# A change to a kernel

A Trainium2 kernel in raw Bass. Each change is traced through the code before it is run; then its result is given, and at the end why.

## The inputs

From the reference program:

~~~python
D_MODEL = 2048
BATCH = 1
SEQ = 256
DEPTH = 2
N_A_LAYERS = DEPTH // 2
N_B_LAYERS = DEPTH - N_A_LAYERS
SSM_WIDTH = D_MODEL // 2
SSM_GROUP = 16
SSM_GROUPS = SSM_WIDTH // SSM_GROUP
SSM_STATE = 64
DT_MIN = 0.001
DT_MAX = 0.1
N_HEADS = 16
HEAD_DIM = 128
N_KV_HEADS = 4
HEADS_PER_KV = N_HEADS // N_KV_HEADS
ATTN_WIDTH = N_HEADS * HEAD_DIM
KV_WIDTH = N_KV_HEADS * HEAD_DIM
N_BRANCH = 3
CMP_BLOCK = 32
CMP_STRIDE = 16
SEL_BLOCK = 64
N_SELECT = 16
WINDOW = 512
Q_BLOCK = 64
B_IN_WIDTH = ATTN_WIDTH * (1 + N_BRANCH) + N_BRANCH * N_HEADS
LN_EPS = 1e-5
DEEPNORM_ALPHA = (2 * DEPTH) ** 0.25
DEEPNORM_BETA = (8 * DEPTH) ** -0.25
MASK_VALUE = -1e30
FORCE_SCORE = 1e6
DEPTH_2 = 1
DIFF_WIDTH = D_MODEL // 2
SB_WIDTH = D_MODEL - DIFF_WIDTH
DIFF_QK_DIM = 64
DIFF_V_DIM = 2 * DIFF_QK_DIM
DIFF_HEADS = DIFF_WIDTH // DIFF_V_DIM
SB_HEAD_DIM = 128
SB_HEADS = SB_WIDTH // SB_HEAD_DIM
D_FF = 4 * D_MODEL
ROPE_THETA = 500000.0
ROPE_FRACTION_DEN = 4
BLOCK_Q = 128
def setup_inputs(seed=0):
    out = dict(first_inputs(seed))
    for name, value in second_inputs(seed + 1).items():
        if name != "x":
            out[name + "_2"] = value
    return out
def setup_inputs(seed=0):
    import zlib
    import numpy as np
    out = dict(_drawn_inputs(seed))
    spreads = {}
    factors = {'a_lam_re': 64.0,
     'a_b_re': 3.596,
     'a_b_im': 3.661,
     'a_c_re': 3.674,
     'a_c_im': 3.496,
     'a_b_glu': 38.178,
     'cmp_pos_k': 61.542,
     'cmp_pos_v': 8.0,
     'lambda_q1_2': 8.0,
     'lambda_k1_2': 8.0}
    for name, (base, spread) in spreads.items():
        noise = np.random.default_rng([zlib.crc32(name.encode()), seed]).standard_normal(out[name].shape)
        drawn = base * np.exp(spread * noise) if base else spread * noise
        out[name] = jnp.asarray(drawn.astype(out[name].dtype))
    for name, factor in factors.items():
        out[name] = (out[name] * factor).astype(out[name].dtype)
    return out
~~~

## The kernel

This version passes the check below. Parts that the changes do not touch are left out, as marked.

~~~python
import math
import numpy as np
import concourse.bass as bass
from concourse import mybir
F32 = mybir.dt.float32
F32R = mybir.dt.float32r
ALU = mybir.AluOpType
ACT = mybir.ActivationFunctionType
AX_X = mybir.AxisListType.X
P = 128
TOK = 256
NT = TOK // P
DM = 2048
KT = DM // P
COLS = 512
SLOTS = 8
SPLIT = 4
# ... lines 18 to 20 left out
CB = SSM_W // P
# ... lines 22 to 25 left out
NCMP, CSTRIDE, CBLOCK = 15, 16, 32
# ... lines 27 to 39 left out
PARAM_DMAS = 7
GROUP_STEPS, QUARTER_STEPS = 62, 8
U_AIN, U_GLU, U_AOUT, U_KV, U_NSA = 0, 4, 5, 7, 14
U_BOUT, U_QKV, U_WOUT, U_MLP = 30, 34, 46, 50
G_AIN, G_GLU, G_AOUT, G_KV, G_NSA = 0, 4, 6, 10, 16
# ... lines 45 to 51 stand in the diff
GLU_ORDER = [(0, 0), (0, 1), (0, 2), (1, 0), (1, 1), (0, 3), (1, 2), (1, 3)]
KINDS = [[2, 0, 1, 3, 4, 5], [0, 1, 2, 3, 4, 5]]
NATURAL = [0, 1, 2, 3, 4, None, None, None, 5, 6, 7] + [None] * 5
SQUARED = [None, 0, 1, 2, 3, None, None, None, 4, 5, 6, 7] + [None] * 4
ROTARY_AT = [(2, 1), (2, 3), (3, 1), (3, 6), (7, 3), (7, 7), (8, 3), (8, 5)]
# ... lines 57 to 59 left out
class Steps:
    def __init__(self, eng, sem):
        self.eng, self.sem, self.base, self.n = eng, sem, 0, 0
    def inc(self, ins):
        ins.then_inc(self.sem, 1)
        self.n += 1
        return self.base + self.n
    def wait(self, value=None):
        self.eng.wait_ge(self.sem, self.base + self.n if value is None else value)
    def link(self, ins):
        self.inc(ins)
        self.wait()
# ... lines 72 to 107 left out
def build(nc, ins, out):
# ... lines 109 to 114 left out
    def sem(name):
        return ctx.enter_context(nc.semaphore(name))
    K1 = 1024
    RAW = at("raw", [P, SLOTS, 2, COLS], F32, base)
    WHL = at("w_high_low", [P, 2, SPLIT, 2, COLS], F32R, base + 32 * K1)
    WH, WL = (WHL[:, part, :, :, :] for part in range(2))
    XX = at("x_high_low", [P, KT, 2, TOK], F32R, base + 64 * K1)
    XH, XL = (XX[:, :, part, :] for part in range(2))
    X = at("x_rows", [P, NT, DM], F32, base + 96 * K1)
    HH = at("h_high", [P, KT, TOK], F32R, base + 112 * K1)
    HL = at("h_low", [P, KT, TOK], F32R, base + 128 * K1)
# ... lines 126 to 139 left out
    PR = small("param_rows", [P, 2, P])
    PT = small("param_cols", [P, 2, P])
# ... lines 142 to 151 left out
    RSTD = small("rstd", [P, 8])
    MHALF = small("minus_half", [P, 8])
    TINY = small("tiny", [P, 2])
    MS = small("mean_squares", [P, 8])
    HNC = small("head_gains", [P, 2])
# ... lines 157 to 181 left out
    core = region(112 * K1, 144 * K1)
# ... lines 183 to 186 left out
    BB = core("b_powers", [P, 2, QST, PH, 2, 16])
# ... lines 188 to 198 left out
    KVC = at("kv_cmp", [P, 2, 2, CSTRIDE, TOK // CSTRIDE, 2, KVH], F32R, base + 112 * K1)
# ... lines 200 to 219 left out
    HN = at("normed_rows", [P, NT, DM], F32, base + 173 * K1)
# ... lines 221 to 236 left out
    SM = att("head_small", [P, 2, 24])
# ... lines 238 to 243 left out
    SUM = mlp("hidden_sums", [P, 2, COLS])
    HID = mlp("hidden_tmp", [P, 2, COLS])
    GF = mlp("last_gain", [P, DM])
    ACC = [ctx.enter_context(nc.psum_tensor(f"acc{i}", [P, NT, COLS], F32)) for i in range(2)]
    BANKS = [ctx.enter_context(nc.psum_tensor(f"banks{i}", [P, 2, COLS], F32)) for i in range(2)]
    BK = [BANKS[i // 2][:, i % 2, :] for i in range(4)]
    PAIRS = ACC + BANKS
    raw_in = [sem(f"raw_in{i}") for i in range(SLOTS)]
    hi_ready = sem("hi_ready")
    lo_ready = sem("lo_ready")
    slot_used = sem("slot_used")
    acc_free = sem("acc_free")
    act_part = sem("act_part")
    h_ready = sem("h_ready")
    tr_full = sem("tr_full")
    tr_tmp = sem("tr_tmp")
    split_done = sem("split_done")
# ... lines 261 to 266 stand in the diff
    params_full, params_done = sem("params_full"), sem("params_done")
    rows_ready = sem("rows_ready")
    tile_full, tile_rows = sem("tile_full"), sem("tile_rows")
    out_ready = sem("out_ready")
    stored = sem("stored")
# ... lines 272 to 299 left out
    ms_rows, rstd_rows = sem("ms_rows"), sem("rstd_rows")
# ... lines 301 to 306 left out
    last_gained, last_scaled = sem("last_gained"), sem("last_scaled")
    def rows_cols(w, row0, col0):
        return w[bass.ds(row0, 2 * P), bass.ds(col0, COLS)].rearrange("(k p) n -> p k n", p=P)
    A_IN, A_GLU, A_OUT, KV_W = ins["a_w_in"][0], ins["a_w_glu"][0], ins["a_w_out"][0], ins["kv_w"]
# ... lines 311 to 313 left out
    C_FILL, Q_FILL = 0, 2
# ... lines 315 to 328 left out
    def _(sp):
        def slot(unit, s, src, view=None):
            if isinstance(unit, int) and unit == U_AIN + 1:
                sp.wait_ge(slot_used, s + 1)
            elif not isinstance(unit, int) or unit > 0:
                sp.wait_ge(lo_ready, unit * SLOTS - SLOTS + s + 1)
            dst = RAW[:, s, :, :] if view is None else view
            sp.dma_start(dst, src).then_inc(raw_in[s], 16)
        def unit_wide(unit, w, col0, row0=0):
            for s in range(SLOTS):
                slot(unit, s, rows_cols(w, row0 + 2 * P * s, col0))
        def unit_half(unit, w, col0):
            for s in range(SLOTS):
                slot(unit, s, rows_cols(w, 2 * P * (s % 4), col0 + COLS * (s // 4)))
        x_in = ins["x"][0].rearrange("(t p) d -> p t d", p=P)
        sp.dma_start(CST[:, 0:CONST_FIRST], ins["consts"][:, 0:CONST_FIRST]).then_inc(const_in, 16)
# ... lines 345 to 352 stand in the diff
        for i, name in enumerate(("a_b_re", "a_b_im")):
            sp.dma_start(BN[:, i, :, :], ins[name][0].rearrange("(s w) p c -> (w p) s c", w=2)).then_inc(bc_in, 16)
        for i, name in enumerate(("a_c_re", "a_c_im")):
            sp.dma_start(CN[:, i, :, :], ins[name][0].rearrange("(k r) c p -> (r c) k p", r=8)).then_inc(bc_in, 16)
        def u_phases(q):
            sp.wait_ge(acc_free, q // 2 + 1)
            if q >= 2:
                sp.wait_ge(ring_full, bu_fill(q - 2, 1) + 1)
            else:
                sp.wait_ge(ring_read, C_FILL + 2)
            for k in range(PH):
                for s4 in range(4):
                    dst = UP[q % 2].rearrange("p (b s) n -> p b s n", b=2)[32 * k:32 * k + 32, :, s4, :]
                    sp.dma_start(dst, UT[32 * s4:32 * s4 + 32, 2 * q:2 * q + 2, PH - 1 - k, :]).then_inc(u_in[q - 1], 16)
        for u in range(1, 4):
            for s in range(SLOTS):
                slot(U_AIN + u, s, rows_cols(A_IN, 2 * P * s, COLS * u))
                if s == 4 and u == 1:
                    sp.dma_start(CST[:, CONST_FIRST:], ins["consts"][:, CONST_FIRST:]).then_inc(const_rest, 16)
# ... lines 372 to 379 left out
        sp.wait_ge(slot_used, SLOTS * (U_GLU + 1))
        sp.dma_start(X[:, :, :], x_in).then_inc(x_loaded, 16)
# ... lines 382 to 403 left out
        for n in range(12):
            half, place = divmod(n, 6)
            unit_wide(U_QKV + n, QKV_W, 1024 * KINDS[half][place] + COLS * half)
        for n, (c, k) in enumerate(OUT_ORDER):
            slot(U_WOUT + n // SLOTS, n % SLOTS, rows_cols(OUT_W, 2 * P * k, COLS * c))
        with sp.Fori(0, 4) as q:
            for j in range(4):
# ... lines 411 to 426 stand in the diff
                first, last = start and j == 0, stop and j == 1
                for n, (xa, wa) in enumerate(((xh, WH), (xh, WL), (xl, WH))):
# ... lines 429 to 435 stand in the diff
                                                    wa[:, k, j, m * P:(m + 1) * P], xa[:, kt + j, :],
                                                    start=first and n == 0 and m % 2 == 0, stop=last and n == 2,
                                                    skip_group_check=True)
            ins_.then_inc(slot_used, 1)
        def gemm(unit, group, mode, xh=XH, xl=XL, ready=None, extras=None, s0=0, s1=SLOTS, kt0=0, parity=None):
            g2 = group if parity is None else parity
            if group >= 2:
                pe.wait_ge(acc_free, group - 1)
# ... lines 444 to 449 left out
        def wide(unit, free, pairs, ready=None, extras=None):
            for s in range(SLOTS):
# ... lines 452 to 455 left out
                for m in range(4):
                    if s == 0 and m % 2 == 0:
                        pe.wait_ge(acc_free, free[m // 2])
                    both = PAIRS[pairs[m // 2]][:, m % 2, :]
                    for j in range(2):
                        nc.tensor.matmul(both, WH[:, k, j, m * P:(m + 1) * P], XX[:, 2 * s + j, :, :].rearrange("p c t -> p (c t)"),
                                         start=s == 0 and j == 0, stop=False, skip_group_check=True)
                    for j in range(2):
                        ins_ = nc.tensor.matmul(both[:, 0:TOK], WL[:, k, j, m * P:(m + 1) * P], XH[:, 2 * s + j, :],
                                                start=False, stop=s == SLOTS - 1 and j == 1, skip_group_check=True)
# ... lines 466 to 474 stand in the diff
                        kt = kt0 + 2 * (s - SPLIT) + j
# ... lines 476 to 482 stand in the diff
                    ins_.then_inc(tile_full, 1)
        def tile_there(first, t, s):
            for m, (t_, k0, width) in enumerate(PORTIONS):
                if t_ == t and k0 == 2 * s:
                    pe.wait_ge(split_done, first + m + 1)
        def by_tile(unit, group, t, s, first):
            k = s % SPLIT
# ... lines 490 to 496 left out
            if t:
                ins_.then_inc(slot_used, 1)
        def tile_turn(first, n, rows=0):
# ... lines 500 to 502 left out
            pe.wait_ge(tile_rows, rows + 4 * t + b + 1)
# ... lines 504 to 506 left out
        def keep_busy(group, n):
            pe.wait_ge(acc_free, group - 1)
# ... lines 509 to 513 left out
        def transposes(first, rows, ready=None, i0=0, i1=8):
            for i in range(i0, i1):
                n = first + i
                if ready is not None:
                    ready(i)
                if i >= 4:
                    pe.wait_ge(tr_tmp, n - 3)
                for j in range(2):
                    for t in range(NT):
                        kt = 2 * i + j
                        ins_ = nc.tensor.transpose(BK[i % 4][:, (j * NT + t) * P:(j * NT + t + 1) * P],
                                                   rows[:, t, kt * P:(kt + 1) * P], ID)
                ins_.then_inc(tr_full, 1)
        def x_turn(piece):
# ... lines 528 to 539 stand in the diff
                                            skip_group_check=True)
            ins_.then_inc(slot_used, 1)
        pe.wait_ge(warm_zero, 1)
# ... lines 543 to 549 stand in the diff
                pe.wait_ge(ssm_in, 48)
            else:
                pe.wait_ge(params_in, 16 * PARAM_DMAS)
            nc.tensor.transpose(ACC[1][:, n, 0:P], PR[:, 1 - n, :], ID).then_inc(params_full, 1)
        def ring(f):
# ... lines 555 to 557 left out
        def c_turn(n):
            bank = ring(C_FILL + n)
            if n == 0:
                pe.wait_ge(bc_in, 64)
                pe.wait_ge(params_done, 2)
                pe.wait_ge(tr_tmp, TR_X + 8)
# ... lines 564 to 570 left out
        def b_turn(q):
            pe.wait_ge(bb_spread, q + 1)
            for n in range(4):
                bank = ring(b_fill(q, n))
                for j in range(4):
                    rows = BB[:, j % 2, 2 * n + j // 2, :, :, :].rearrange("p k w c -> p (k w c)")
                    ins_ = nc.tensor.transpose(bank[:, j * P:(j + 1) * P], rows, ID)
                ins_.then_inc(ring_full, 1)
        def u_turn():
            bank = ring(u_fill())
            pe.wait_ge(acc_free, 1)
# ... lines 582 to 587 left out
        def bu(q):
# ... lines 589 to 593 left out
            for ri in range(2):
                bank = ring(bu_fill(q, ri))
# ... lines 596 to 599 left out
        def taps(q):
            pe.wait_ge(cx_first, q + 1)
            pe.wait_ge(cx_spread, q + 1)
            bank = ring(tap_fill(q))
            for cb in range(2):
                for s4 in range(4):
                    st = 4 * cb + s4
                    for ri in range(2):
                        cols = BB[:, ri, st, 0, :, :].rearrange("p w c -> p (w c)")
# ... lines 609 to 627 left out
        def y(q):
            pe.wait_ge(hs_ready, q + 1)
            y_ = BK[3].rearrange("p (b t) -> p b t", b=2)
            for cb in range(2):
                for i in range(PH):
                    for ri in range(2):
                        for s4 in range(4):
                            st = 4 * cb + s4
                            late = i < PH - 1
                            ins_ = nc.tensor.matmul(y_[32 * s4:32 * s4 + 32, cb, i * NB + late:(i + 1) * NB],
                                                    CX[q % 2][:, i + 1 if late else 0, ri, st, :, :].rearrange("p w c -> p (w c)"),
                                                    H[:, ri, st, 0:NB - late], start=False, stop=ri == 1, skip_group_check=True)
# ... lines 640 to 645 stand in the diff
                x_turn(2)
            if tau == 3:
                x_turn(3)
            if tau == 7:
                c_turn(0)
# ... lines 651 to 735 left out
        for n in range(SLOTS):
# ... lines 737 to 741 left out
            for i8 in range(8):
                i = 8 * s4 + i8
                half, i16 = divmod(i, CSTRIDE)
                rows = KVC[:, kv_, half, i16, half:half + NCMP, :, :].rearrange("p n s h -> p (n s h)")
# ... lines 746 to 771 left out
        for kt in range(KT):
# ... lines 773 to 899 left out
        def head_turn(order, turned):
            pe.wait_ge(on_dve, order + 1)
            bank = BK[3] if order % 8 < 4 else BK[2]
# ... lines 903 to 917 left out
        def sb_sums(n):
# ... lines 919 to 923 left out
            nc.tensor.matmul(BK[1][:, P:TOK], const("ones"), c[:, TOK:384], start=False, stop=True,
                             skip_group_check=True).then_inc(sb_summed, 1)
# ... lines 926 to 961 left out
        def residual_turns(chunk):
            pe.wait_ge(acc_free, G_WOUT + chunk + 1)
            for i in (2 * chunk, 2 * chunk + 1):
                if i >= 4:
                    pe.wait_ge(split_done, TR_H2 + i - 3)
                for j in range(2):
                    for t in range(NT):
                        kt = 2 * i + j
# ... lines 970 to 973 left out
        for n, (c, k) in enumerate(OUT_ORDER):
            if k == 0:
                pe.wait_ge(acc_free, G_WOUT + c - 1)
# ... lines 977 to 985 left out
        def quarter(q, first, last):
            g0 = q * 8 + G_MLP
            for j in range(4):
                wide(q * 8 + (U_MLP + j), (g0 - 1, g0) if j == 0 else (g0 + (j - 1), g0 + (j - 1)), (0, 1) if j % 2 == 0 else (2, 3),
                     ready=split_ready(TR_H2) if first and j == 0 else None,
                     extras=(lambda s: residual_turns(3) if s == 0 else None) if first and j == 0 else None)
            for j in range(4):
                pe.wait_ge(acc_free, g0 + (3 if j < 2 else 4))
                apart = last and j == 3
# ... lines 995 to 1003 stand in the diff
    @block.scalar
    def _(act):
        seen = [WHOLE]
        def high(base_, n=1):
            for _ in range(n):
# ... lines 1009 to 1011 left out
                act.wait_ge(raw_in[s], base_ * 2 + 16 * (p // SLOTS + 1))
                if not isinstance(base_, int) or base_ + p >= SPLIT:
                    act.wait_ge(slot_used, base_ + (p - SPLIT + 1))
                first_one = isinstance(base_, int) and base_ + p == WHOLE
                nc.scalar.activation(WH[:, s % SPLIT, :, :], RAW[:, s, :, :], ACT.Copy).then_inc(hi_ready, WHOLE + 1 if first_one else 1)
        def unit(base_=0, first=None, extras=None, ticks=SLOTS):
# ... lines 1018 to 1021 left out
                if extras is not None:
                    extras(s)
        def done(ticks, base_=0):
            act.wait_ge(slot_used, base_ + ticks)
        def squares(c):
            cols = slice(c * COLS, (c + 1) * COLS)
# ... lines 1028 to 1033 stand in the diff
                (PR[96:128, 1, :], ins["cmp_pos_v"])]
        for dst, src in rows:
            act.dma_start(dst, src).then_inc(ssm_in, 16)
        def params_copy(n, i):
            act.wait_ge(params_full, n)
            nc.scalar.activation(PT[:, i, :], ACC[1][:, n - 1, 0:P], ACT.Copy).then_inc(params_done, 1)
        def x_cols(i0, i1):
            for i in range(i0, i1):
                act.wait_ge(tr_full, TR_X + i + 1)
                for j in range(2):
                    kt = 2 * i + j
                    ins_ = nc.scalar.activation(XF[kt // 8][:, kt % 8, :].rearrange("p (i n) -> p i n", i=PH),
                                                phases(BK[i % 4][:, j * TOK:(j + 1) * TOK]), ACT.Copy)
                ins_.then_inc(tr_tmp, 1)
        def rounded(i0, i1):
# ... lines 1049 to 1055 stand in the diff
        def c_copy(n):
            bank = filled(C_FILL + n)
            for ri in range(2):
                ins_ = nc.scalar.activation(CC[:, ri, 16 * n:16 * n + 16, :].rearrange("p s c -> p (s c)"),
                                            bank[:, 256 * ri:256 * ri + 256], ACT.Copy, scale=-1.0 if ri else 1.0)
# ... lines 1061 to 1089 left out
        def b_copy(q):
            for n in range(4):
                bank = filled(b_fill(q, n))
# ... lines 1093 to 1095 left out
        def u_turned():
            bank = filled(u_fill())
            nc.scalar.activation(UP[0][:, :, :].rearrange("p s n -> p (s n)"), bank[:, :], ACT.Copy).then_inc(ring_read, 1)
        def bu_copy(q):
            if q:
                act.wait_ge(inputs_read, q)
            for ri in range(2):
                bank = filled(bu_fill(q, ri))
                nc.scalar.activation(BU[:, ri, :, :].rearrange("p s n -> p (s n)"), bank[:, :], ACT.Copy).then_inc(ring_read, 1)
        def taps_copy(q):
            bank = filled(tap_fill(q))
# ... lines 1107 to 1121 left out
        def decay(q):
            if q:
                act.wait_ge(scanned, q)
            nc.scalar.activation(DECAY[:, :, 1:NB], SP[:, 6, 8 * q:8 * q + 8].unsqueeze(2).to_broadcast([P, QST, NB - 1]),
                                 ACT.Copy).then_inc(decay_ready, 1)
        def u_copy(au):
            done(SLOTS * (au + 1))
            if au == 0:
                act.wait_ge(split_done, TR_X + 8)
            for b in range(2):
                ins_ = nc.scalar.activation(UT[:, 4 * au + 2 * b:4 * au + 2 * b + 2, :, :].rearrange("p m i n -> p (m i n)"),
                                            ACC[au][:, b, :], ACT.Copy)
            ins_.then_inc(acc_free, 1)
        def z_epilogue(zu):
            for b in range(2):
                if b == 0:
                    done(SLOTS * (zu + 3))
                nc.scalar.activation(ZT[:, 4 * zu + 2 * b:4 * zu + 2 * b + 2, :].rearrange("p m t -> p (m t)"),
                                     ACC[zu][:, b, :], ACT.Tanh, scale=0.5).then_inc(act_part, 1)
        def gelu(q):
            act.wait_ge(y_full, q + 1)
# ... lines 1143 to 1148 stand in the diff
                x_cols(2, 4)
                params_copy(2, 0)
                rounded(0, 2)
            if tau == 1:
                act.wait_ge(tab_dve, 1)
                nc.scalar.activation(SP[:, 1, :], SP[:, 3, :], ACT.Exp)
                nc.scalar.activation(SP[:, 6, :], SP[:, 3, :], ACT.Exp, scale=float(PH)).then_inc(tab_act, 1)
            if tau == 2:
                act.wait_ge(tab_dve, 2)
                nc.scalar.activation(SP[:, 4:6, :], SP[:, 4:6, :], ACT.Sin, scale=SINK).then_inc(tab_act, 1)
# ... lines 1159 to 1172 left out
            if tau == 5:
                act.wait_ge(tab_dve, 3)
                nc.scalar.activation(BASE[:, :, :, :], BASE[:, :, :, :], ACT.Sin, scale=SINK).then_inc(tab_act, 1)
# ... lines 1176 to 1234 left out
        for tau in range(4 * SLOTS):
# ... lines 1236 to 1257 left out
        def tile_turned(first, m, row, gain, bias):
# ... lines 1259 to 1262 left out
            for kt in range(k0, k0 + width):
                j = kt - k0
                ins_ = nc.scalar.activation(TMP[:, m % 2, :, :].rearrange("p j t -> p (j t)")[:, j * P:(j + 1) * P],
                                            BK[k0 // 4][:, kt % 4 * P:(kt % 4 + 1) * P], ACT.Identity,
                                            scale=PT[:, row, gain + kt:gain + kt + 1], bias=PT[:, row, bias + kt:bias + kt + 1])
# ... lines 1268 to 1272 left out
        def half_copy(unit_, group, dst, scale=1.0):
# ... lines 1274 to 1285 left out
        def kvc_high(n):
            for k in range(4):
                b, half = divmod(k, 2)
# ... lines 1289 to 1291 left out
        unit(ticks=SLOTS - 3)
        unit(first=lambda: half_copy(U_KV, G_KV, VS[:, 0, :]))
        unit(first=lambda: kvc_copy(0), extras=lambda s: kvc_high(0) if s == 1 else None)
        unit(first=lambda: kvc_copy(1), extras=lambda s: kvc_high(1) if s == 1 else None)
# ... lines 1296 to 1299 left out
        unit(first=keys_high)
# ... lines 1301 to 1312 left out
        unit(first=lambda: (half_copy(U_KV + 5, G_KV + 4, flat(KW[:, 0:2, :])), comp_rows()), extras=comp_hidden)
        unit(first=lambda: half_copy(U_KV + 6, G_KV + 5, VW[:, 0, :]))
# ... lines 1315 to 1399 left out
        def raw_epilogue(n):
# ... lines 1401 to 1405 left out
            for b in range(2):
                src = PAIRS[(place % 2, 1 + place)[b]][:, :, 0:TOK] if n < 2 else ACC[(G_QKV + place) % 2][:, b, :].rearrange("p (m t) -> p m t", m=2)
                nc.scalar.activation(dst[:, 2 * b:2 * b + 2, :], src, ACT.Copy,
                                     scale=64 ** -0.5 if n % 2 == 0 else 1.0).then_inc(rot_raw, 1)
# ... lines 1410 to 1422 left out
        def norm_squares(order):
            act.wait_ge(c_full, order + 1)
            for t in range(NT):
                ins_ = nc.scalar.activation(JUNK[:, t, :], BK[3][:, t * P:(t + 1) * P], ACT.Square,
                                            accum_out=SM[:, order % 2, 8 + t:9 + t])
            ins_.then_inc(ss_act, 1)
        def head_copy(kind, order):
            act.wait_ge(tr_full, TR_MIX + order + 1)
            act.wait_ge(split_done, TR_MIX + order - 1)
            nc.scalar.activation(TMP[:, order % 2, 0, :], BK[2 if kind else 3][:, 0:TOK], ACT.Identity, bias=0.0,
                                 scale=HNC[:, kind:kind + 1]).then_inc(tr_tmp, 1)
        def second_stage(kind, j, i):
            for h in range(4):
                n = 4 * j + h
                order = 8 * j + (0 if kind == "diff" else 4) + h
                if kind == "diff":
                    if i == 4 * h:
                        for m in range(2):
# ... lines 1441 to 1444 left out
                            for t in range(NT):
                                lo, w = (0, P) if t == 0 else (P, TOK)
                                ins_ = nc.scalar.activation(dst[:, n % 2, lo:lo + w], BK[m][:, lo:lo + w], ACT.Exp,
                                                            bias=SM[:, n % 2, 2 * m + t:2 * m + t + 1], scale=-1.0,
                                                            accum_out=SM[:, n % 2, 4 + 2 * m + t:5 + 2 * m + t])
# ... lines 1450 to 1493 left out
        def gained(chunk):
            for i in (2 * chunk, 2 * chunk + 1):
                act.wait_ge(tr_full, TR_H2 + i + 1)
                for j in range(2):
                    kt = 2 * i + j
                    ins_ = nc.scalar.activation(XH[:, kt, :], BK[i % 4][:, j * TOK:(j + 1) * TOK], ACT.Copy,
                                                scale=PT[:, 0, 48 + kt:49 + kt])
# ... lines 1501 to 1508 left out
        for ticks, chunks in ((7, (0, 1)), (8, (2,)), (4, ())):
# ... lines 1510 to 1512 left out
            for c in chunks:
                act.wait_ge(acc_free, G_WOUT + c + 1)
                squares(c)
        def halves(j, b):
            return PAIRS[b if j % 2 == 0 else 2 + b].rearrange("p m (c t) -> p m c t", c=2)
        def hidden(q, j):
            act.wait_ge(slot_used, q * 64 + SLOTS * (U_MLP + j + 1))
            for b in range(2):
                if j:
                    act.wait_ge(hid_dve, q * 8 + (2 * j - 1 + b))
                nc.scalar.activation(SUM[:, b, :].rearrange("p (m t) -> p m t", m=2), halves(j, b)[:, :, 1, :], ACT.Copy).then_inc(hid_part, 1)
            for b in range(2):
                act.wait_ge(hid_dve, q * 8 + (2 * j + b + 1))
                kt = 4 * j + 2 * b
                nc.scalar.activation(flat(HH[:, kt:kt + 2, :]), HID[:, b, :], ACT.Copy).then_inc(hid_high, 1)
        def quarter(q, base_, last, extras=None):
            for j in range(8):
# ... lines 1530 to 1532 left out
                if last and j >= 5:
                    act.wait_ge(acc_free, G_MLP + 24 + j)
                    squares(j - 5)
        base_ = SLOTS * U_MLP
        assert seen[0] == base_ + LEAD, seen[0]
        quarter(0, 0, False, last_chunk)
        with act.Fori(1, 3) as q:
            seen[0] = LEAD
            quarter(q, q * 64 + base_, False)
        seen[0] = base_ + 192 + LEAD
        quarter(3, 0, True)
# ... lines 1544 to 1552 stand in the diff
    def _(v):
        steps = Steps(v, dve_steps)
        seen = [WHOLE]
        V = nc.vector
        def low(base_, n=1):
            for _ in range(n):
# ... lines 1559 to 1561 left out
                k = p % SPLIT
                V.tensor_tensor(WL[:, k, :, :], RAW[:, p % SLOTS, :, :], WH[:, k, :, :].bitcast(F32), ALU.subtract).then_inc(
                    lo_ready, WHOLE + 1 if isinstance(base_, int) and base_ + p == WHOLE else 1)
        def unit(base_=0, first=None, extras=None, ticks=SLOTS, ahead=None):
# ... lines 1566 to 1594 left out
        def split_turned(first, i0=0, i1=8):
# ... lines 1596 to 1840 left out
        for tau in range(4 * SLOTS):
# ... lines 1842 to 1884 left out
        def residual(unit_done, pair, chunk, alpha=None):
# ... lines 1886 to 1954 left out
        def half_copy(unit_, group, dst, scale=1.0):
# ... lines 1956 to 1991 left out
        unit(ticks=SLOTS - 3)
        unit(first=lambda: half_copy(U_KV, G_KV, VS[:, 1, :]))
        unit(first=lambda: kvc_add(0), extras=kvc_lows(0))
        unit(first=lambda: kvc_add(1), extras=kvc_lows(1))
# ... lines 1996 to 2004 left out
        unit(first=keys_sum)
# ... lines 2006 to 2032 left out
        unit(first=lambda: half_copy(U_KV + 5, G_KV + 4, flat(KW[:, 2:4, :])), extras=gate_parts)
        unit(first=lambda: half_copy(U_KV + 6, G_KV + 5, VW[:, 1, :]), extras=compressed)
# ... lines 2035 to 2378 left out
        def gained_left(chunk):
            for i in (2 * chunk, 2 * chunk + 1):
                v.wait_ge(tr_tmp, TR_H2 + i + 1)
                for j in range(2):
                    kt = 2 * i + j
# ... lines 2384 to 2406 left out
        def hidden(q, j):
            for b in range(2):
                v.wait_ge(hid_part, q * 8 + (2 * j + b + 1))
                both = PAIRS[b if j % 2 == 0 else 2 + b].rearrange("p m (c t) -> p m c t", c=2)
                sum_ = SUM[:, b, :].rearrange("p (m t) -> p m t", m=2)
# ... lines 2412 to 2416 left out
            for b in range(2):
                if b:
                    v.wait_ge(acc_free, q * 8 + (G_MLP + j + 1))
# ... lines 2420 to 2425 left out
            for b in range(2):
                kt = 4 * j + 2 * b
                v.wait_ge(hid_high, q * 8 + (2 * j + b + 1))
                V.tensor_tensor(flat(HL[:, kt:kt + 2, :]), HID[:, b, :], f32(flat(HH[:, kt:kt + 2, :])), ALU.subtract).then_inc(h_ready, 1)
        def quarter(q, base_, last, extras=None):
# ... lines 2431 to 2450 left out
        def last_gains(c):
            cols = slice(c * COLS, (c + 1) * COLS)
            v.wait_ge(row_squares, 13 + c)
            for t in range(NT):
                ins_ = V.tensor_tensor(X[:, t, cols], X[:, t, cols], GF[:, cols], ALU.mult)
                if t and c == 1:
# ... lines 2457 to 2482 stand in the diff
        steps = Steps(pool, pool_steps)
        GP.memset(PR[:, 0, :], 0.0).then_inc(pool_steps, 1)
        pool.wait_ge(pool_steps, 1)
        tiles = lambda w: w.rearrange("(k p) -> k p", p=P)
        rows = [(PR[0:16, 0, :], tiles(ins["ln_g"][0])), (PR[16:32, 0, :], tiles(ins["ln_b"][0])),
                (PR[32:48, 0, :], tiles(ins["ln1_2"][0])), (PR[48:64, 0, :], tiles(ins["ln2_2"][0])),
                (PR[64:72, 0, :], tiles(ins["a_d"][0])), (PR[72:80, 0, :], tiles(ins["a_b_glu"][0])),
                (PR[80:112, 0, :], ins["cmp_pos_k"])]
        assert len(rows) == PARAM_DMAS
        for dst, src in rows:
            pool.dma_start(dst, src).then_inc(params_in, 16)
        for i, name in enumerate(("diff_head_norm_2", "sb_head_norm_2")):
            pool.dma_start(HNC[:, i:i + 1], ins[name][0].rearrange("(p o) -> p o", o=1)).then_inc(hn_in, 16)
# ... lines 2496 to 2498 left out
        pool.wait_ge(tr_full, TR_X + 8)
        for i in range(2):
            GP.memset(CX[i][:, :, :, :, :, :], 0.0).then_inc(zeroed, 1)
        def rsqrt(n, t0=0, t1=NT):
            pool.wait_ge(ms_rows, n)
            GP.tensor_tensor(RSTD[:, t0:t1], MS[:, t0:t1], MHALF[:, t0:t1], ALU.pow).then_inc(rstd_rows, 1)
# ... lines 2505 to 2509 left out
        for i, name in enumerate(("cmp_w2_k", "cmp_w2_v")):
            pool.dma_start(W2[:, i, :], ins[name]).then_inc(kvp_in, 16)
        for half in range(2):
            cols = slice(half * DM // 2, (half + 1) * DM // 2)
            if half:
                pool.wait_ge(pool_steps, steps.n)
            for i, name in enumerate(("ln_g", "ln_b")):
                pool.dma_start(GB[:, i, :], ins[name][0][cols].partition_broadcast(P)).then_inc(gain_in, 16)
# ... lines 2518 to 2524 left out
            for n in range(4):
                t, part_ = n % 2, slice(n // 2 * COLS, (n // 2 + 1) * COLS)
                xr = X[:, t, half * DM // 2 + n // 2 * COLS:half * DM // 2 + (n // 2 + 1) * COLS]
# ... lines 2528 to 2599 left out
~~~

## The check

Each version is built for the chip and then run in the instruction-level simulator with its race detector on. The run must end, and the outputs must be finite and agree with the reference within bounds. A version can fail by a data race, a semaphore race, a deadlock, NaN or inf, wrong values, a read of memory that it has not written, or a refusal by the build. The simulator fills memory that was never written with NaN and refuses most reads of bytes that still belong to an earlier tile.

## Change 1, to the kernel above

~~~diff
--- before.py
+++ after.py
@@ -45,7 +45,8 @@
 G_BOUT, G_QKV, G_WOUT, G_MLP = 32, 36, 48, 52
 N_UNITS = 82
 LAST_ROOT, LAST_TILE = 6, 3
-WARM = 5
+LAST_COLS = 896
+WARM = 4
 OUT_ORDER = ([(c, k) for c in range(2) for k in range(6)] + [(c, k) for k in (6, 7) for c in range(2)]
              + [(c, k) for c in (2, 3) for k in range(SLOTS)])
 OUT_DONE = [15, 16, 24, 32]
@@ -261,6 +262,7 @@
     x_loaded = sem("x_loaded")
     const_in, params_in, ssm_in = sem("const_in"), sem("params_in"), sem("ssm_in")
     const_rest, xh_ready = sem("const_rest"), sem("xh_ready")
+    x_ahead, w_first = sem("x_ahead"), sem("w_first")
     x_first = [sem(f"x_first{i}") for i in range(4)]
     bc_in, kvp_in, gain_in = sem("bc_in"), sem("kvp_in"), sem("gain_in")
     dve_steps, pool_steps = sem("dve_steps"), sem("pool_steps")
@@ -345,8 +347,11 @@
         def x_piece(i):
             cols = slice(i * COLS, (i + 1) * COLS)
             sp.dma_start(X[:, :, cols], x_in[:, :, cols]).then_inc(x_first[i], 16)
-        x_piece(0)
-        for s in range(SLOTS):
+        first_w = rows_cols(A_IN, 0, 0)
+        sp.dma_start(RAW[:, 0, 0, :], first_w[:, 0, :]).then_inc(w_first, 16)
+        sp.dma_start(X[:, :, 2 * P:COLS], x_in[:, :, 2 * P:COLS]).then_inc(x_first[0], 16)
+        sp.dma_start(RAW[:, 0, 1, :], first_w[:, 1, :]).then_inc(raw_in[0], 16)
+        for s in range(1, SLOTS):
             slot(U_AIN, s, rows_cols(A_IN, 2 * P * s, 0))
             if s in (1, 3, 4):
                 x_piece(1 + (1, 3, 4).index(s))
@@ -411,16 +416,14 @@
                 unit_wide(q * 8 + (U_MLP + j), M_IN, q * 2048 + COLS * j)
             for j in range(4):
                 unit_wide(q * 8 + (U_MLP + 4 + j), M_OUT, COLS * j, q * 2048)
-        for t in range(NT):
-            for c in (2, 3):
-                sp.wait_ge(out_ready, 2 * t + c - 1)
-                cols = slice(c * COLS, (c + 1) * COLS)
-                sp.dma_start(out[0, t * P:(t + 1) * P, cols], X[:, t, cols]).then_inc(stored, 16)
-        sp.wait_ge(stored, 16 * 3 * NT)
+        for n, (t, c0, c1) in enumerate(((0, 2 * COLS, 3 * COLS), (0, 3 * COLS, DM), (1, LAST_COLS, DM))):
+            sp.wait_ge(out_ready, n + 1)
+            sp.dma_start(out[0, t * P:(t + 1) * P, c0:c1], X[:, t, c0:c1]).then_inc(stored, 16)
+        sp.wait_ge(stored, 16 * 5)
     TR_X, TR_X1, TR_Y, TR_H, TR_MIX, TR_H2 = 0, 8, 17, 25, 34, 50
     @block.tensor
     def _(pe):
-        def tick(tau, s, mode, pair, kt, start, stop, xh, xl):
+        def tick(tau, s, mode, pair, kt, start, stop, xh, xl, halves=False):
             k = s % SPLIT
             pe.wait_ge(lo_ready, tau + 1)
             for j in range(2):
@@ -429,7 +432,7 @@
                     if mode == "rows":
                         for t in range(NT):
                             ins_ = nc.tensor.matmul(PAIRS[pair][:, t, :], xa[:, kt + j, t * P:(t + 1) * P], wa[:, k, j, :],
-                                                    start=first and n == 0, stop=last and n == 2)
+                                                    start=first and n == 0, stop=last and n == 2, skip_group_check=halves)
                     else:
                         for m in range(4):
                             ins_ = nc.tensor.matmul(ACC[pair][:, m // 2, (m % 2) * TOK:(m % 2 + 1) * TOK],
@@ -466,9 +469,25 @@
                 ins_.then_inc(slot_used, 1)
                 if extras is not None:
                     extras(s)
-        def tiles_apart(unit, pair, kt0, start, xh, xl):
+        def last_halves(pair, kt0, free):
+            for half in range(2):
+                cols = slice(half * COLS // 2, (half + 1) * COLS // 2)
+                bank = ACC[0][:, 0, 0:COLS // 2] if half else PAIRS[pair][:, 1, cols]
+                if half:
+                    pe.wait_ge(acc_free, free)
+                for s in (SLOTS - 2, SLOTS - 1):
+                    for j in range(2):
+                        kt = kt0 + 2 * (s - SPLIT) + j
+                        for n, (xa, wa) in enumerate(((HH, WH), (HH, WL), (HL, WH))):
+                            ins_ = nc.tensor.matmul(bank, xa[:, kt, P:2 * P], wa[:, s % SPLIT, j, cols],
+                                                    start=half == 1 and s == SLOTS - 2 and j == 0 and n == 0,
+                                                    stop=s == SLOTS - 1 and j == 1 and n == 2, skip_group_check=True)
+                ins_.then_inc(slot_used if half else tile_full, 2 if half else 1)
+        def tiles_apart(unit, pair, kt0, start, xh, xl, halves=False):
             for t in range(NT):
                 for s in range(SPLIT, SLOTS):
+                    if halves and t and s >= SLOTS - 2:
+                        continue
                     if t == 0:
                         pe.wait_ge(lo_ready, unit * SLOTS + s + 1)
                     for j in range(2):
@@ -476,7 +495,7 @@
                         for n, (xa, wa) in enumerate(((xh, WH), (xh, WL), (xl, WH))):
                             ins_ = nc.tensor.matmul(PAIRS[pair][:, t, :], xa[:, kt, t * P:(t + 1) * P], wa[:, s % SPLIT, j, :],
                                                     start=start and s == SPLIT and j == 0 and n == 0,
-                                                    stop=s == SLOTS - 1 and j == 1 and n == 2)
+                                                    stop=s == SLOTS - 1 and j == 1 and n == 2, skip_group_check=halves)
                     if t:
                         ins_.then_inc(slot_used, 1)
                 if t == 0:
@@ -528,12 +547,13 @@
             pe.wait_ge(x_first[piece], 16)
             transposes(TR_X, X, None, 2 * piece, 2 * piece + 2)
         def whole_tick(s):
-            pe.wait_ge(raw_in[s], 16)
+            if s:
+                pe.wait_ge(raw_in[s], 16)
             pe.wait_ge(tr_tmp, TR_X + s + 1)
             for j in range(2):
                 kt = 2 * s + j
-                if kt == 1:
-                    params_turn(0)
+                if s == 0:
+                    pe.wait_ge(*((raw_in[0], 16) if j else (w_first, 16)))
                 for m in range(4):
                     ins_ = nc.tensor.matmul(ACC[0][:, m // 2, (m % 2) * TOK:(m % 2 + 1) * TOK], RAW[:, s, j, m * P:(m + 1) * P],
                                             XF[kt // 8][:, kt % 8, :], start=kt == 0 and m % 2 == 0, stop=False,
@@ -543,7 +563,8 @@
         for n in range(WARM):
             nc.tensor.matmul(BK[3][:, 0:TOK], T1[:, 0, 0:P], T1[:, 0, 0:TOK], start=True, stop=True)
         pe.wait_ge(const_in, 16)
-        x_turn(0)
+        pe.wait_ge(x_ahead, 16)
+        transposes(TR_X, X, None, 0, 1)
         def params_turn(n):
             if n == 0:
                 pe.wait_ge(rows_set, 1)
@@ -640,6 +661,10 @@
             ins_.then_inc(y_full, 1)
         def beside(tau):
             if tau == 0:
+                pe.wait_ge(x_first[0], 16)
+                transposes(TR_X, X, None, 1, 2)
+                params_turn(0)
+            if tau == 1:
                 x_turn(1)
                 params_turn(1)
             if tau == 2:
@@ -995,9 +1020,11 @@
                 for s in range(SPLIT if apart else SLOTS):
                     if j == 0:
                         pe.wait_ge(h_ready, q * 8 + (8 + s + 1))
-                    tick((q * 8 + (U_MLP + 4 + j)) * SLOTS + s, s, "rows", j, 2 * s, s == 0, s == SLOTS - 1, HH, HL)
+                    tick((q * 8 + (U_MLP + 4 + j)) * SLOTS + s, s, "rows", j, 2 * s, s == 0, s == SLOTS - 1, HH, HL,
+                         halves=apart)
                 if apart:
-                    tiles_apart(U_MLP + 31, j, 2 * SPLIT, False, HH, HL)
+                    tiles_apart(U_MLP + 31, j, 2 * SPLIT, False, HH, HL, halves=True)
+                    last_halves(j, 2 * SPLIT, g0 + 5)
         for q in range(4):
             quarter(q, q == 0, q == 3)
     SINK = 6.283185
@@ -1028,6 +1055,8 @@
             for t in range(NT):
                 ins_ = nc.scalar.activation(HN[:, t, cols], X[:, t, cols], ACT.Square, accum_out=CS[:, t, c:c + 1])
             ins_.then_inc(row_squares, 1)
+        x_in = ins["x"][0].rearrange("(t p) d -> p t d", p=P)
+        act.dma_start(X[:, :, 0:2 * P], x_in[:, :, 0:2 * P]).then_inc(x_ahead, 16)
         act.dma_start(LDT[64:96, :], ins["a_log_dt"][0].rearrange("(s w) -> s w", w=2)).then_inc(dt_in, 16)
         rows = [(PR[0:32, 1, :], ins["a_lam_re"][0].rearrange("(s w) p -> s (w p)", w=2)),
                 (PR[32:64, 1, :], ins["a_lam_im"][0].rearrange("(s w) p -> s (w p)", w=2)),
@@ -1049,7 +1078,7 @@
             for i in range(i0, i1):
                 act.wait_ge(tr_tmp, TR_X + i + 1)
                 nc.scalar.activation(XH[:, 2 * i:2 * i + 2, :], XF[i // 4][:, 2 * i % 8:2 * i % 8 + 2, :], ACT.Copy).then_inc(xh_ready, 1)
-        x_cols(0, 2)
+        x_cols(0, 1)
         def filled(f):
             act.wait_ge(ring_full, f + 1)
             return BK[f % 3]
@@ -1143,6 +1172,7 @@
             nc.scalar.activation(YT[:, 2 * q:2 * q + 2, :].rearrange("p m t -> p (m t)"), BK[3][:, :], ACT.Gelu_apprx_tanh).then_inc(gelu_done, 1)
         def beside(tau):
             if tau == 0:
+                x_cols(1, 2)
                 params_copy(1, 1)
                 act.wait_ge(params_done, 1)
                 nc.scalar.activation(SP[:, 0, :], PT[:, 1, 64:96], ACT.Exp).then_inc(tab_act, 1)
@@ -1544,9 +1574,10 @@
         def last_tile(t):
             act.wait_ge(last_gained, 1)
             act.wait_ge(rstd_rows, LAST_ROOT + t)
-            nc.scalar.activation(X[:, t, 0:DM // 2], X[:, t, 0:DM // 2], ACT.Copy, scale=RSTD[:, t:t + 1]).then_inc(last_scaled, 1)
+            cols = slice(0, LAST_COLS if t else DM // 2)
+            nc.scalar.activation(X[:, t, cols], X[:, t, cols], ACT.Copy, scale=RSTD[:, t:t + 1]).then_inc(last_scaled, 1)
             act.wait_ge(last_scaled, t + 1)
-            act.dma_start(out[0, t * P:(t + 1) * P, 0:DM // 2], X[:, t, 0:DM // 2]).then_inc(stored, 16)
+            act.dma_start(out[0, t * P:(t + 1) * P, cols], X[:, t, cols]).then_inc(stored, 16)
         for t in range(NT):
             last_tile(t)
     @block.vector
@@ -2457,26 +2488,45 @@
                     ins_.then_inc(last_gained, 1)
                 else:
                     steps.inc(ins_)
-        def last_tile(t):
-            xr = X[:, t, 3 * COLS:]
-            if t:
-                v.wait_ge(slot_used, SLOTS * (U_MLP + 32))
-            else:
-                v.wait_ge(tile_full, LAST_TILE)
-            steps.link(V.scalar_tensor_tensor(xr, PAIRS[3][:, t, :], RSTD[:, 4 + t:5 + t], xr, ALU.mult, ALU.add))
-            V.tensor_tensor_reduce(HN[:, t, 3 * COLS:], xr, xr, 1.0 / DM, MS[:, NT + t:NT + t + 1], ALU.mult, ALU.add,
-                                   accum_out=MS[:, t:t + 1]).then_inc(ms_rows, 1)
-            v.wait_ge(rstd_rows, LAST_ROOT + t)
-            V.tensor_scalar(X[:, t, 2 * COLS:3 * COLS], X[:, t, 2 * COLS:3 * COLS], RSTD[:, t:t + 1], None,
+        def first_tile():
+            xr = X[:, 0, 3 * COLS:]
+            v.wait_ge(tile_full, LAST_TILE)
+            steps.link(V.scalar_tensor_tensor(xr, PAIRS[3][:, 0, :], RSTD[:, 4:5], xr, ALU.mult, ALU.add))
+            V.tensor_tensor_reduce(HN[:, 0, 3 * COLS:], xr, xr, 1.0 / DM, MS[:, NT:NT + 1], ALU.mult, ALU.add,
+                                   accum_out=MS[:, 0:1]).then_inc(ms_rows, 1)
+            v.wait_ge(rstd_rows, LAST_ROOT)
+            V.tensor_scalar(X[:, 0, 2 * COLS:3 * COLS], X[:, 0, 2 * COLS:3 * COLS], RSTD[:, 0:1], None,
                             ALU.mult, ALU.bypass).then_inc(out_ready, 1)
-            V.scalar_tensor_tensor(xr, xr, RSTD[:, t:t + 1], GF[:, 3 * COLS:], ALU.mult, ALU.mult).then_inc(out_ready, 1)
+            V.scalar_tensor_tensor(xr, xr, RSTD[:, 0:1], GF[:, 3 * COLS:], ALU.mult, ALU.mult).then_inc(out_ready, 1)
+        def last_tile():
+            xr = X[:, 1, 3 * COLS:]
+            v.wait_ge(tile_full, LAST_TILE + 1)
+            steps.link(V.scalar_tensor_tensor(xr, PAIRS[3][:, 1, :], RSTD[:, 5:6], xr, ALU.mult, ALU.add))
+            for half in range(2):
+                xr = X[:, 1, 3 * COLS + half * COLS // 2:3 * COLS + (half + 1) * COLS // 2]
+                if half:
+                    v.wait_ge(slot_used, SLOTS * (U_MLP + 32))
+                    steps.link(V.scalar_tensor_tensor(xr, ACC[0][:, 0, 0:COLS // 2], RSTD[:, 5:6], xr, ALU.mult, ALU.add))
+                before_, sum_ = (MS[:, NT:NT + 1], MS[:, 1:2]) if half else (MS[:, NT + 1:NT + 2], MS[:, NT:NT + 1])
+                ins_ = V.tensor_tensor_reduce(HN[:, 1, 3 * COLS + half * COLS // 2:3 * COLS + (half + 1) * COLS // 2], xr, xr, 1.0 / DM, before_,
+                                              ALU.mult, ALU.add, accum_out=sum_)
+                if half:
+                    ins_.then_inc(ms_rows, 1)
+                else:
+                    steps.link(ins_)
+            v.wait_ge(ms_rows, LAST_ROOT + 1)
+            xr = X[:, 1, 3 * COLS:]
+            steps.link(V.tensor_tensor(xr, xr, GF[:, 3 * COLS:], ALU.mult))
+            v.wait_ge(rstd_rows, LAST_ROOT + 1)
+            xr = X[:, 1, LAST_COLS:]
+            V.tensor_scalar(xr, xr, RSTD[:, 1:2], None, ALU.mult, ALU.bypass).then_inc(out_ready, 1)
         v.wait_ge(gain_in, 112)
         for c in range(3):
             last_gains(c)
         steps.link(V.tensor_reduce(MS[:, 0:NT], CS[:, :, 0:3], AX_X, ALU.add))
         steps.inc(V.tensor_scalar(MS[:, NT:2 * NT], MS[:, 0:NT], 1.0 / DM, NORM_EPS, ALU.mult, ALU.add))
-        for t in range(NT):
-            last_tile(t)
+        first_tile()
+        last_tile()
     @block.gpsimd
     def _(pool):
         GP = nc.gpsimd
~~~

### Trace

1. The hunks in order.
 - Constants: `LAST_COLS = 896`, `WARM` 5 to 4. Two new semaphores, `x_ahead` and `w_first`.
 - SP start: slot 0 of `RAW` comes in two halves (`w_first`, `raw_in[0]`). SP loads X columns 256:512 (`x_first[0]`).
 - SP end: three output stores, and `stored` is awaited at 16*5.
 - PE `tick`: a `halves` flag sets `skip_group_check`. New `last_halves`, and `tiles_apart` skips t=1, s=6,7.
 - PE start: `whole_tick`, the first transposes and `beside(0)`/`beside(1)` are re-staged, and `params_turn(0)` moves.
 - PE `quarter`: calls `last_halves(j, 8, g0 + 5)`.
 - ACT: DMA of X columns 0:256, `x_cols(0, 1)`, then `x_cols(1, 2)` in `beside(0)`. `last_tile` has width 1024 for t=0 and 896 for t=1.
 - DVE: `last_tile(t)` becomes `first_tile` and `last_tile`, touching MS, X, HN, `ms_rows` and `out_ready`.

2. First loads. ACT writes X[:, :, 0:256] with +16 on `x_ahead`; SP writes X[:, :, 256:512] with +16 on `x_first[0]`. Together they cover the old piece 0, and the ranges are disjoint. PE waits `x_ahead` 16, then `transposes(TR_X, X, None, 0, 1)` reads kt 0 and 1, which are columns 0:256. In `beside(0)` it waits `x_first[0]` 16, and i=1 reads columns 256:512. Each reader waits for its own full DMA count; the Trainium skill's DMA page states that only the full 16 means the data has landed.

3. Can `raw_in[0]` at 16 be taken for a whole slot while the first half is still in flight? In `whole_tick(0)`, j=0 waits `w_first` 16 and j=1 waits `raw_in[0]` 16, so the matmuls of kt 0 and 1 each have their half. ACT's `high` starts from `seen = [WHOLE]`. SP's unit-2 wait `lo_ready >= 2*8-8+s+1` is 9 at s=0, and with WHOLE = 6 `high` starts at slot 6, so ACT does not read slot 0 of unit 0 of `RAW`. The refill of slot 0 waits `slot_used` 1, which PE raises after both waits. Closed.

4. Does the new staging deadlock?
 - PE: transposes i=0 give `tr_full` 1; ACT `x_cols(0, 1)` gives `tr_tmp` 1; `whole_tick(0)` passes.
 - PE `beside(0)`: i=1 gives `tr_full` 2, and `params_turn(0)` gives `params_full` 1.
 - ACT `beside(0)`: `x_cols(1, 2)` gives `tr_tmp` 2, `params_copy(1, 1)` passes, then the Exp runs, then `x_cols(2, 4)` waits `tr_full` 3.
 - PE: `whole_tick(1)` needs `tr_tmp` 2, already given. `beside(1)` runs `x_turn(1)` (i=2,3) and `params_turn(1)`, giving `tr_full` 4 and `params_full` 2.
 - ACT continues: `tr_tmp` 3 and 4, then `params_copy(2, 0)`. `whole_tick(2)` needs 3.
 The calls of `beside` are in left-out lines. If PE called it before `whole_tick` of the same tau, the same waits would still be met. In `beside(2)`, i=4 and 5 need `tr_tmp` 1 and 2. No cycle.

5. Moved `params_turn(0)`. It writes ACC[1][:, 0, 0:128] while ACC[0] accumulates, so the banks differ. `params_turn(1)` writes ACC[1][:, 1], and ACT may be reading bank 0 of ACC[1] then: again another bank. Before unit 1 starts in ACC[1], `c_turn(0)` at tau 7 waits `params_done` 2. The later reload of X follows `slot_used`, which follows PE's wait on `x_ahead`. Four warm matmuls instead of five change nothing else in BK[3]. Closed.

6. `last_halves`, with j=3: PAIRS[3] is BANKS[1]. For s = 6,7 and j = 0,1, kt = 8 + 2*(s-4) + j gives 12..15, and the weight slots are s%4 = 2,3: exactly the skipped ticks. Half 0 adds columns 0:256 into BANKS[1][:, 1] with start False. Half 1 puts columns 256:512 into ACC[0][:, 0, 0:256], starting at s=6, j=0, n=0. The high and low weights were awaited in the t=0 pass through `lo_ready`, up to s=7.

7. Is ACC[0] free? The wait is `acc_free >= g0 + 5` with g0 = 24 + G_MLP, so G_MLP + 29. ACT's `squares(0)` waits `G_MLP + 24 + j` at j=5, the same value, meaning chunk 0's residual has consumed ACC[0]. That residual precedes the final tile on DVE, so no cycle forms. While half 1 writes ACC[0] bank 0, DVE reads BANKS[1]; no bank is shared.

8. Counts. For t=1, `slot_used` rises once each at s=4 and 5 and by 2 after half 1: four, as before, so `SLOTS * (U_MLP + 32)` is reached only when half 1 ends. `tile_full` goes to 3 after t=0 and 4 after half 0. The Trainium skill's TensorE page says matmuls complete in program order, so the last matmul's increment covers the earlier ones.

9. Is an unstopped half bank refused when read? Columns 256:512 of BANKS[1][:, 1] never get a stop. The passing `wide` sets stop only on `both[:, 0:TOK]`, and ACT's `hidden` reads `halves(j, b)[:, :, 1, :]`, which is columns 256:512 of such a bank. The new group carries `skip_group_check` from its first tick through `halves=apart`. The PSUM page allows a synchronised read of a partial sum. Closed.

10. DVE arithmetic for t=1. After `tile_full` 4, the full-width add takes X + RSTD[:, 5] * BANKS[1][:, 1]: columns 0:256 are complete, columns 256:512 lack s=6,7. After `slot_used`, the second add supplies RSTD[:, 5] * ACC[0] on X columns 1792:2048. The sums are linear, so the result is the old one. One PSUM tensor input each time.

11. MS columns. `first_tile` reads MS[:, 2] and writes MS[:, 0]. Half 0 reads MS[:, 3] and writes MS[:, 2]; half 1 reads MS[:, 2] and writes MS[:, 1]. Is MS[:, 2] overwritten before it is read? `first_tile` waits `rstd_rows` 6, which follows its reduce. Half 0 is `steps.link`ed before half 1. MS[:, 3] was set after the last gains and is awaited by the first link. Epsilon enters once.

12. `ms_rows` is awaited at LAST_ROOT + 1 = 7. `rsqrt` waits `ms_rows` n and raises `rstd_rows` by one, and ACT waits `rstd_rows` 6 and 7 for the two tiles. The arguments of the `rsqrt` calls are left out; one-to-one numbering makes the second reduce the seventh. The wait orders the in-place GF multiply behind the reduce that reads X.

13. Columns 896:1024 of X[:, 1]. The gain on them, c=1 and t=1, raises `last_gained`, not `dve_steps`. Does DVE then scale them unordered? The c=2 gains and both MS instructions follow on the same queue, and every later `steps.link` waits for them. The Trainium skill describes DVE's queue as strict FIFO, so those completions cover the earlier write; the kernel signals only a last instruction elsewhere too, as in `x_cols`. ACT scales only 0:896.

14. Output. `out_ready` reaches 1 and 2 in `first_tile` and 3 after X[:, 1, 896:] is scaled. SP stores (0, 1024:1536), (0, 1536:2048) and (1, 896:2048); ACT stores (0, 0:1024) and (1, 0:896). All columns are covered once. Five stores give 80 = 16*5.

15. No fault was found on the printed lines. The riskiest new access is half 1's write into ACC[0], closed by `pe.wait_ge(acc_free, free)` at g0 + 5. What remains open is the `ms_rows` numbering in left-out lines. The forecast is that the version passes.

Verdict before the run: it passes the check (chance of passing: 88 in 100).

### Result

The version passed the check. It also gave the right result on a Trainium2 chip.

## Why change 1 passed

A near version failed with a data race:

~~~text
PsumBankConflict: PSUM bank conflict (core 0): DVE READ(banks1) and the earlier PE WRITE(banks1) both use PSUM bank 7, partitions 0-31, and nothing orders them: the earlier instruction is PE instruction #11002 and engine DVE is only synchronized with PE instructions through #10996.
Prior Instruction I-13953 :  PE Matmult out=[dt.float32@banks1_set+768:[[1024, 128], [1, 256]]] in=[dt.float32r@w_high_low_50_set+3840:[[8192, 128], [1, 256]], dt.float32r@h_low_54_set+3968:[[4096, 128], [1, 128]]] start_tensor_calc=False stop_tensor_calc=True tile_size=(128, 128) tile_position=(0, 0)  update:S[slot_used]++1
[cut]
~~~

From that version to this one:

~~~diff
--- before.py
+++ after.py
@@ -470,19 +470,22 @@
                 if extras is not None:
                     extras(s)
-        def last_halves(unit, pair, kt0):
-            s = SLOTS - 1
+        def last_halves(pair, kt0, free):
             for half in range(2):
                 cols = slice(half * COLS // 2, (half + 1) * COLS // 2)
-                for j in range(2):
-                    kt = kt0 + 2 * (s - SPLIT) + j
-                    for n, (xa, wa) in enumerate(((HH, WH), (HH, WL), (HL, WH))):
-                        ins_ = nc.tensor.matmul(PAIRS[pair][:, 1, cols], xa[:, kt, P:2 * P], wa[:, s % SPLIT, j, cols],
-                                                start=False, stop=j == 1 and n == 2, skip_group_check=True)
-                ins_.then_inc(slot_used if half else tile_full, 1)
+                bank = ACC[0][:, 0, 0:COLS // 2] if half else PAIRS[pair][:, 1, cols]
+                if half:
+                    pe.wait_ge(acc_free, free)
+                for s in (SLOTS - 2, SLOTS - 1):
+                    for j in range(2):
+                        kt = kt0 + 2 * (s - SPLIT) + j
+                        for n, (xa, wa) in enumerate(((HH, WH), (HH, WL), (HL, WH))):
+                            ins_ = nc.tensor.matmul(bank, xa[:, kt, P:2 * P], wa[:, s % SPLIT, j, cols],
+                                                    start=half == 1 and s == SLOTS - 2 and j == 0 and n == 0,
+                                                    stop=s == SLOTS - 1 and j == 1 and n == 2, skip_group_check=True)
+                ins_.then_inc(slot_used if half else tile_full, 2 if half else 1)
         def tiles_apart(unit, pair, kt0, start, xh, xl, halves=False):
             for t in range(NT):
                 for s in range(SPLIT, SLOTS):
-                    if halves and t and s == SLOTS - 1:
-                        last_halves(unit, pair, kt0)
+                    if halves and t and s >= SLOTS - 2:
                         continue
                     if t == 0:
@@ -1022,4 +1025,5 @@
                 if apart:
                     tiles_apart(U_MLP + 31, j, 2 * SPLIT, False, HH, HL, halves=True)
+                    last_halves(j, 2 * SPLIT, g0 + 5)
         for q in range(4):
             quarter(q, q == 0, q == 3)
@@ -2496,15 +2500,15 @@
             V.scalar_tensor_tensor(xr, xr, RSTD[:, 0:1], GF[:, 3 * COLS:], ALU.mult, ALU.mult).then_inc(out_ready, 1)
         def last_tile():
+            xr = X[:, 1, 3 * COLS:]
+            v.wait_ge(tile_full, LAST_TILE + 1)
+            steps.link(V.scalar_tensor_tensor(xr, PAIRS[3][:, 1, :], RSTD[:, 5:6], xr, ALU.mult, ALU.add))
             for half in range(2):
-                cols = slice(3 * COLS + half * COLS // 2, 3 * COLS + (half + 1) * COLS // 2)
-                xr = X[:, 1, cols]
+                xr = X[:, 1, 3 * COLS + half * COLS // 2:3 * COLS + (half + 1) * COLS // 2]
                 if half:
                     v.wait_ge(slot_used, SLOTS * (U_MLP + 32))
-                else:
-                    v.wait_ge(tile_full, LAST_TILE + 1)
-                steps.link(V.scalar_tensor_tensor(xr, PAIRS[3][:, 1, half * COLS // 2:(half + 1) * COLS // 2], RSTD[:, 5:6], xr,
-                                                  ALU.mult, ALU.add))
+                    steps.link(V.scalar_tensor_tensor(xr, ACC[0][:, 0, 0:COLS // 2], RSTD[:, 5:6], xr, ALU.mult, ALU.add))
                 before_, sum_ = (MS[:, NT:NT + 1], MS[:, 1:2]) if half else (MS[:, NT + 1:NT + 2], MS[:, NT:NT + 1])
-                ins_ = V.tensor_tensor_reduce(HN[:, 1, cols], xr, xr, 1.0 / DM, before_, ALU.mult, ALU.add, accum_out=sum_)
+                ins_ = V.tensor_tensor_reduce(HN[:, 1, 3 * COLS + half * COLS // 2:3 * COLS + (half + 1) * COLS // 2], xr, xr, 1.0 / DM, before_,
+                                              ALU.mult, ALU.add, accum_out=sum_)
                 if half:
                     ins_.then_inc(ms_rows, 1)
~~~

The tightest spot is the overlap of the last half's matmuls with DVE's work on the half already finished. After half 0, PE raises `tile_full`, and DVE reads `PAIRS[3][:, 1, :]` while PE is already on half 1. That is safe because `bank = ACC[0][:, 0, 0:COLS // 2] if half else PAIRS[pair][:, 1, cols]` puts half 1 in another bank. `pe.wait_ge(acc_free, free)`, at G_MLP + 29, keeps PE off that bank until chunk 0's residual has been taken. DVE reads ACC[0] only after `slot_used`.

The near version wrote both halves to `PAIRS[pair][:, 1, cols]`. Its message shows PE writing `banks1_set+768`, which is 512 + 256, the second half of that bank. DVE was ordered only through PE #10996, and the write is #11002. Six instructions apart is exactly half 1's 2 × 3 matmuls, the last carrying `update:S[slot_used]++1`.

Disjoint columns did not help. The message counts the conflict by bank and partitions. The PSUM page gives the same rule: a TensorE write and a VectorE read in one bank and quadrant collide, even on different columns. The near version on a chip: not run.

The trace in hindsight. Steps 6 and 7 decided it: separate bank, and `acc_free` at G_MLP + 29. Step 13 goes from "strict FIFO" to "those completions cover the earlier write"; the vector page measures stale reads between two consecutive ops of one engine without a semaphore, while here `steps.link` waits for the increments of later DVE ops. That page also says that one intervening op removes them, and here several ops lie between the gain and the scaling. The simulator run accepted the ordering, and a chip run gave right values; neither proves the general inference. Step 3's `WHOLE` of 6 and step 12's `rsqrt` numbering rest on left-out lines. The result settles that the awaited counts are reached and that the unstopped columns of step 9 are accepted by the simulator.

To carry over. When a PSUM tile is split so that one part is read while the matmuls of another part run, check that the parts lie in different banks, not merely different columns, and that the new bank's previous reader is awaited.
